# A change to a kernel

A Trainium2 kernel in raw Bass. Each change is traced through the code before it is run; then its result is given, and at the end why.

## The inputs

From the reference program:

~~~python
D_MODEL = 1024
BATCH = 1
SEQ = 512
DEPTH = 1
MEM_LEN = 256
MLA_HEADS = 8
MLA_Q_RANK = 384
MLA_KV_RANK = 256
MLA_NOPE = 64
MLA_ROPE = 32
MLA_V = 64
Q_BLOCK = 128
RET_HEADS = 4
RET_DK = 128
RET_DV = 128
RET_CHUNK = 128
MIX_WIDTH = MLA_HEADS * MLA_V + RET_HEADS * RET_DV
IN_WIDTHS = (MLA_Q_RANK, MLA_KV_RANK, MLA_ROPE,
             RET_HEADS * RET_DK, RET_HEADS * RET_DK, RET_HEADS * RET_DV, RET_HEADS * RET_DV)
IN_WIDTH = sum(IN_WIDTHS)
IN_SPLITS = tuple(int(s) for s in np.cumsum(IN_WIDTHS)[:-1])
X_HEADS = 4
X_HEAD_DIM = D_MODEL // X_HEADS
PEER_KEYS = 128
PEER_EXPERTS = PEER_KEYS * PEER_KEYS
PEER_HEADS = 8
PEER_TOPK = 16
PEER_DKEY = 256
PEER_BLOCK = 128
ROPE_BASE = 10000.0
EPS = 1e-6
NEG = -1e30
kernel_name = "hymba_mla_retention_peer_block"
_drawn_inputs = setup_inputs
def setup_inputs(seed: int = 0) -> dict:
    key = jax.random.key(seed)
    ks = jax.random.split(key, 24)
    f32 = jnp.float32
    def nrm(k, shape, scale):
        return jax.random.normal(k, shape, f32) * scale
    def gain(k, shape):
        return 1.0 + 0.02 * jax.random.normal(k, shape, f32)
    L = DEPTH
    return {
        "x": nrm(ks[0], (BATCH, SEQ, D_MODEL), 1.0),
        "mem": nrm(ks[1], (BATCH, MEM_LEN, D_MODEL), 1.0),
        "g_mix": gain(ks[2], (L, D_MODEL)),
        "w_in": nrm(ks[3], (L, D_MODEL, IN_WIDTH), D_MODEL ** -0.5),
        "g_q_lora": gain(ks[4], (L, MLA_Q_RANK)),
        "w_uq": nrm(ks[5], (L, MLA_Q_RANK, MLA_HEADS * (MLA_NOPE + MLA_ROPE)), MLA_Q_RANK ** -0.5),
        "g_kv_lora": gain(ks[6], (L, MLA_KV_RANK)),
        "w_ukv": nrm(ks[7], (L, MLA_KV_RANK, MLA_HEADS * (MLA_NOPE + MLA_V)), MLA_KV_RANK ** -0.5),
        "g_ret_gn": gain(ks[8], (L, RET_HEADS * RET_DV)),
        "w_o": nrm(ks[9], (L, MIX_WIDTH, D_MODEL), MIX_WIDTH ** -0.5),
        "g_xattn": gain(ks[10], (L, D_MODEL)),
        "g_mem": gain(ks[11], (L, D_MODEL)),
        "w_xq": nrm(ks[12], (L, D_MODEL, D_MODEL), D_MODEL ** -0.5),
        "w_xkv": nrm(ks[13], (L, D_MODEL, 2 * D_MODEL), D_MODEL ** -0.5),
        "w_xo": nrm(ks[14], (L, D_MODEL, D_MODEL), D_MODEL ** -0.5),
        "g_ffn": gain(ks[15], (L, D_MODEL)),
        "w_pq": nrm(ks[16], (L, D_MODEL, PEER_HEADS * PEER_DKEY), D_MODEL ** -0.5),
        "sub_keys": nrm(ks[17], (L, 2, PEER_KEYS, PEER_DKEY // 2), (PEER_DKEY // 2) ** -0.5),
        "u_experts": nrm(ks[18], (L, PEER_EXPERTS, D_MODEL), D_MODEL ** -0.5),
        "v_experts": nrm(ks[19], (L, PEER_EXPERTS, D_MODEL), PEER_HEADS ** -0.5),
        "g_final": gain(ks[20], (D_MODEL,)),
    }
def setup_inputs(seed=0):
    import zlib
    import numpy as np
    out = dict(_drawn_inputs(seed))
    spreads = {}
    factors = {'g_q_lora': 6.967,
     'g_kv_lora': 5.881,
     'g_ret_gn': 3.401,
     'g_xattn': 6.751,
     'g_mem': 5.644,
     'g_final': 8.702,
     'g_ffn': 8.0}
    for name, (base, spread) in spreads.items():
        noise = np.random.default_rng([zlib.crc32(name.encode()), seed]).standard_normal(out[name].shape)
        drawn = base * np.exp(spread * noise) if base else spread * noise
        out[name] = __import__('jax').numpy.asarray(drawn.astype(out[name].dtype))
    for name, factor in factors.items():
        out[name] = (out[name] * factor).astype(out[name].dtype)
    return out
~~~

## The kernel

This version passes the check below. Parts that the changes do not touch are left out, as marked.

~~~python
from contextlib import ExitStack
import numpy as np
import concourse.bass as bass
from concourse import mybir
P = 128
ALU = mybir.AluOpType
ACT = mybir.ActivationFunctionType
AX = mybir.AxisListType
F32 = mybir.dt.float32
U32 = mybir.dt.uint32
SEQ, D = 512, 1024
NBLK = SEQ // P
GROUPS = ((0,), (1,), (2, 3))
GMAX = max(len(g) for g in GROUPS)
DC = D // P
H, NOPE, ROPE, VD = 8, 64, 32, 64
QK = NOPE + ROPE
QR, KVR = 384, 256
RH, RD = 4, 128
MEM = 256
MT = MEM // P
XH, XD = 4, 256
PH, KEYS, TOPK = 8, 128, 16
CW = 256
W_SLOTS = 4
ROWS = 12
UNROLL = 3
BANKS = 5
SUM_BANK = 6
HEAD_STEPS = 2 * TOPK + 1
DVE_ROWS = TOPK + TOPK // 2
PE_ROWS = TOPK // 2
DIAGS = 8
EARLY = 4
LAG = 2
SCRATCH = 4544
EPS = 1e-6
NEG = -1e30
LOW = -3.0e38
MLA_SCALE = QK ** -0.5
X_SCALE = XD ** -0.5
CONST = {}
_at = 0
for _name, _n in (("ident", P), ("causal", P), ("ret_mask", P), ("iota", TOPK), ("key_decay", RH),
                  ("zeta", RH), ("xi", RH), ("xi2", RH), ("eps", 1), ("ret_cos", NBLK * 64),
                  ("ret_sin", NBLK * 64), ("mla_cos", NBLK * 16), ("mla_sin", NBLK * 16)):
    CONST[_name] = (_at, _at + _n)
    _at += _n
CONST_W = _at
GAINS = {"g_mix": DC, "g_mem": DC, "g_xattn": DC, "g_ffn": DC, "g_q_lora": QR // P, "g_kv_lora": KVR // P,
         "g_ret_gn": RH * RD // P}
def constants():
    f = np.float32
    c = np.zeros((P, CONST_W), f)
    def put(name, value):
        a, b = CONST[name]
        c[:, a:b] = value
    i = np.arange(P)
    put("ident", np.eye(P, dtype=f))
    put("causal", np.where(i[None, :] <= i[:, None], f(0), f(NEG)))
    put("ret_mask", np.where(i[None, :] >= i[:, None], f(1), f(0)))
    put("iota", np.arange(TOPK, dtype=f)[None, :])
    gamma = 1.0 - 2.0 ** (-5.0 - np.arange(RH))
    scale = RD ** -0.5
    put("key_decay", scale * gamma[None, :] ** -(i[:, None] + 1.0))
    put("zeta", scale * gamma[None, :] ** (P - 1.0 - i[:, None]))
    put("xi", gamma[None, :] ** (i[:, None] + 1.0))
    put("xi2", gamma[None, :] ** (2 * (i[:, None] + 1.0)))
    put("eps", EPS)
    pos = np.arange(SEQ, dtype=f)
    for name, dim in (("ret", RD), ("mla", ROPE)):
        inv = f(1) / (f(10000.0) ** (np.arange(0, dim, 2, dtype=f) / f(dim)))
        ang = (pos[:, None] * inv[None, :]).astype(f).reshape(NBLK, P, dim // 2).transpose(1, 0, 2)
        put(name + "_cos", np.cos(ang).reshape(P, -1))
        put(name + "_sin", np.sin(ang).reshape(P, -1))
    return c
def chunk_list():
    out = []
    for g in range(len(GROUPS)):
        out += [(g, "in", c) for c in range(3)] + [(g, "uq", 0), (g, "uq", 1), (g, "ukv", 0)]
        if g == 0:
            for h in range(XH):
                out += [(g, "xk", h), (g, "xv", h)]
        for h in range(RH):
            out += [(g, "qk", h), (g, "vg", h)]
        out += [(g, "o", c) for c in range(4)]
        out += [(g, "xq", h) for h in range(XH)] + [(g, "xo", c) for c in range(4)]
        out += [(g, "pq", h) for h in range(PH)]
    return out
def norm_list():
    out = []
    for g, blocks in enumerate(GROUPS):
        out += [("mix", b) for b in blocks]
        if g == 0:
            out += [("mem", m) for m in range(MT)]
        out += [("x", b) for b in blocks] + [("ffn", b) for b in blocks]
    return out + [("fin", b) for b in range(NBLK)]
def nth(item, b, items):
    blocks = next(g for g in GROUPS if b in g)
    return items * blocks[0] + item * len(blocks) + b - blocks[0] + 1
SHARES = {"mla": 1.0, "ret": 2.0, "add": 1.3, "x": 2.0, "choose": 0.67}
assert UNROLL * 2 * TOPK % ROWS == 0
class Head:
    def __init__(self, at, turn=0):
        self.at, self.turn = at, turn
    def times(self, per_head, more):
        return self.turn * (UNROLL * per_head) + (self.at * per_head + more)
    def slot(self, row):
        return (self.at * 2 * TOPK + row) % ROWS
    def landed(self, row):
        return self.turn * (16 * UNROLL * 2 * TOPK // ROWS) + 16 * ((self.at * 2 * TOPK + row) // ROWS + 1)
def in_loops(eng, first, last, body):
    turns = (last - first) // UNROLL
    if turns > 1:
        with eng.Fori(0, turns) as turn:
            for u in range(UNROLL):
                body(Head(first + u, turn))
        first += turns * UNROLL
    for n in range(first, last):
        body(Head(n))
def step_plan():
    plan = {}
    places = []
    for g, blocks in enumerate(GROUPS):
        nb = len(blocks)
        kinds = (["mla"] * (H * nb) + ["ret"] * (RH * nb) + ["add"] * 4 + ["x"] * (XH * nb) + ["add"] * 4
                 + ["choose"] * (3 * PH * nb))
        places.append([(g, i, SHARES[k] * (nb if k == "add" else 1)) for i, k in enumerate(kinds)])
        for i in range(len(kinds)):
            plan[(g, i)] = range(0)
    for g, blocks in enumerate(GROUPS):
        chosen = 3 * PH * len(blocks)
        where = places[g][-chosen + 3 * len(blocks):]
        heads = PH * len(blocks)
        if g + 1 < len(GROUPS):
            where = where + places[g + 1][:-3 * PH * len(GROUPS[g + 1])]
        else:
            heads = EARLY
        total = heads * HEAD_STEPS
        first = blocks[0] * PH * HEAD_STEPS
        whole, seen, done = sum(w for *_, w in where), 0.0, 0
        for gg, i, w in where:
# ... lines 143 to 148 left out
    def __init__(self, sem):
        self.sem, self.n = sem, 0
class Tile:
    def __init__(self, ap, full, free, use):
        self.ap, self.full, self.free = ap, (full, use), (free, use)
def build_trunk(nc, t, out, consts):
# ... lines 155 to 158 left out
    plan = step_plan()
    loop_from = GROUPS[-1][0] * PH + EARLY
    with ExitStack() as ctx:
        def sb(name, shape, dt=F32):
            return ctx.enter_context(nc.sbuf_tensor(name, shape, dt))
        def sem(name):
            return ctx.enter_context(nc.semaphore(name))
        banks = [ctx.enter_context(nc.psum_tensor(f"bank{k}", [P, 512], F32)) for k in range(8)]
# ... lines 167 to 175 left out
        r_state = sb("r_state", [P, RH, RD])
        xk = sb("xk", [P, 2 * XH, MEM])
        xv = sb("xv", [P, MT, D])
        sk = sb("sk", [P, 2, KEYS])
# ... lines 180 to 206 left out
        def cut(*shape):
            n = int(np.prod(shape))
            ap = scratch[:, at[0]:at[0] + n]
            at[0] += n
            assert at[0] <= SCRATCH
            names = "abc"[:len(shape)]
            if len(shape) == 1:
                return ap
            return ap.rearrange(f"p ({' '.join(names)}) -> p {' '.join(names)}",
                                **dict(zip(names, shape)))
# ... lines 217 to 247 left out
        def const(name):
            a, b = CONST[name]
            return cst[:, a:b]
# ... lines 251 to 267 left out
        lora_std = Signal(sem("lora_std"))
        lora_normed = Signal(sem("lora_normed"))
        q_roped = Signal(sem("q_roped"))
        k_joined = Signal(sem("k_joined"))
        mla_top = Signal(sem("mla_top"))
        mla_out = Signal(sem("mla_out"))
        ret_roped = Signal(sem("ret_roped"))
        ret_exp = Signal(sem("ret_exp"))
        ret_gated = Signal(sem("ret_gated"))
        ret_kz_ready = Signal(sem("ret_kz_ready"))
        ret_s_ready = Signal(sem("ret_s_ready"))
        r_ready = Signal(sem("r_ready"))
        gn_var = Signal(sem("gn_var"))
        gn_std = Signal(sem("gn_std"))
        mixed = Signal(sem("mixed"))
        mix_added = Signal(sem("mix_added"))
        x_top = Signal(sem("x_top"))
        x_out = Signal(sem("x_out"))
        x_added = Signal(sem("x_added"))
        best_ready = Signal(sem("best_ready"))
        soft_ready = Signal(sem("soft_ready"))
        expert_ready = Signal(sem("expert_ready"))
        stage_step = sem("stage_step")
        dve_used = sem("dve_used")
        pe_used = sem("pe_used")
        diag_ready = sem("diag_ready")
        sum_taken = Signal(sem("sum_taken"))
        row_claimed = sem("row_claimed")
        gelu_ready = sem("gelu_ready")
        weights_ready = sem("weights_ready")
        t_ready = Signal(sem("t_ready"))
        out_ready = Signal(sem("out_ready"))
        tiles = {}
        uses = [0] * 8
        turn = [0]
        chunk_freed = {}
        def tile(*name):
            return tiles[name]
        block = ctx.enter_context(nc.Block())
        @block.tensor
        def _(pe):
            def open_tile(name, long_lived=False):
                if long_lived:
                    k = BANKS
                else:
                    k = turn[0] % BANKS
                    turn[0] += 1
                if uses[k]:
                    pe.wait_ge(bank_free[k], uses[k])
                uses[k] += 1
                tiles[name] = Tile(banks[k], bank_full[k], bank_free[k], uses[k])
                return tiles[name]
            def expert_step(head, step, start=False, stop=False):
                k = step - TOPK - 1
                if k < 0 or k % 2 == 0:
                    return
                s = head.slot(TOPK + k)
                pe.wait_ge(diag_ready, head.times(PE_ROWS, k // 2 + 1))
                pe.wait_ge(row_in[s], head.landed(TOPK + k))
                for i in range(2):
                    ins = pe.matmul(banks[SUM_BANK + i][:, :], diag[:, k // 2, :],
                                    rows[:, s, i * 512:(i + 1) * 512], start=start, stop=stop)
                ins.then_inc(pe_used, 1)
            place = [0]
            later = []
            def experts(steps):
                for at_step in steps:
                    n, step = divmod(at_step, HEAD_STEPS)
                    start = n % PH == 0 and step == TOPK + 2
                    if start and n:
                        pe.wait_ge(sum_taken.sem, n // PH)
                    expert_step(Head(n), step, start, n % PH == PH - 1 and step == 2 * TOPK)
            def hook(g):
                experts(later)
                later[:] = plan[(g, place[0])]
                place[0] = place[0] + 1 if (g, place[0] + 1) in plan else 0
            def turn_over(tl, src, n, rows_out=P):
                for i in range(n):
                    ins = pe.transpose(tl.ap[0:rows_out, i * P:(i + 1) * P], src(i), ident)
                ins.then_inc(tl.full[0], 1)
            def weights(g, kind, n):
                no = chunk_no[(g, kind, n)]
                slot, use = no % W_SLOTS, no // W_SLOTS
                pe.wait_ge(w_in_slot[slot], 32 * (use + 1))
                return w_ring[:, slot, :].rearrange("p (c n) -> p c n", c=DC)
            def release(g, kind, n, tl):
                chunk_freed[(g, kind, n)] = tl.full
            def left_operand(kind, blocks, done, value):
                for j, b in enumerate(blocks):
                    pe.wait_ge(done.sem, value(b))
                    for i in range(2):
                        tl = open_tile((kind, b, i))
                        turn_over(tl, lambda c: mix[:, j, (4 * i + c) * P:(4 * i + c + 1) * P], 4)
            def rows_product(g, kind, n, width, blocks, tag, src):
                w = weights(g, kind, n)
                for j, b in enumerate(blocks):
                    if n == 0:
                        pe.wait_ge(*tile(src, b, 1).free)
                    tl = open_tile((tag, n, b))
                    for c in range(DC):
                        ins = pe.matmul(tl.ap[:, 0:width], a_t[:, c, j * P:(j + 1) * P], w[:, c, 0:width],
                                        start=c == 0, stop=c == DC - 1)
                    ins.then_inc(tl.full[0], 1)
                release(g, kind, n, tl)
            def columns_product(g, kind, n, blocks, tag, src):
                w = weights(g, kind, n)
                if n == 0:
                    for b in blocks:
                        pe.wait_ge(*tile(src, b, 1).free)
                for i in range(2):
                    tl = open_tile((tag, n, i))
                    for c in range(DC):
                        ins = pe.matmul(tl.ap[:, 0:len(blocks) * P], w[:, c, i * P:(i + 1) * P],
                                        a_t[:, c, 0:len(blocks) * P], start=c == 0, stop=c == DC - 1)
                    ins.then_inc(tl.full[0], 1)
                release(g, kind, n, tl)
            def memory_product(n):
                h = n // 2
                if n == 0:
                    for m in range(MT):
                        pe.wait_ge(*tile("mem_t", m, 1).free)
                if n % 2 == 0:
                    w = weights(0, "xk", h)
                    for i in range(2):
                        tl = open_tile(("xk", h, i))
                        for c in range(DC):
                            ins = pe.matmul(tl.ap[:, 0:MEM], w[:, c, i * P:(i + 1) * P], mem_t[:, c, :],
                                            start=c == 0, stop=c == DC - 1)
                        ins.then_inc(tl.full[0], 1)
                    release(0, "xk", h, tl)
                else:
                    w = weights(0, "xv", h)
                    for m in range(MT):
                        tl = open_tile(("xv", h, m))
                        for c in range(DC):
                            ins = pe.matmul(tl.ap[:, 0:CW], mem_t[:, c, m * P:(m + 1) * P], w[:, c, :],
                                            start=c == 0, stop=c == DC - 1)
                        ins.then_inc(tl.full[0], 1)
                    release(0, "xv", h, tl)
            pe.wait_ge(const_in, 16)
            for g, blocks in enumerate(GROUPS):
                if g == 0:
                    pe.wait_ge(sub_in, 16)
                    tl = open_tile(("sk",))
                    turn_over(tl, lambda p: rows[:, 1, p * P:(p + 1) * P], 2)
                left_operand("mix_t", blocks, normed, lambda b: norm_no[("mix", b)] + 1)
                for c in range(3):
                    rows_product(g, "in", c, CW if c < 2 else QR + KVR + ROPE - 2 * CW, blocks, "mp", "mix_t")
                if g == 0:
                    for m in range(MT):
                        pe.wait_ge(normed.sem, norm_no[("mem", m)] + 1)
                        for i in range(2):
                            tl = open_tile(("mem_t", m, i))
                            turn_over(tl, lambda c: mem_rows[:, m, (4 * i + c) * P:(4 * i + c + 1) * P], 4)
                for j, b in enumerate(blocks):
                    pe.wait_ge(lora_normed.sem, b + 1)
                    for i, n in ((0, 3), (1, 2)):
                        tl = open_tile(("lora_t", b, i))
                        turn_over(tl, lambda c: mp[:, j, (3 * i + c) * P:(3 * i + c + 1) * P], n)
                    for i in range(2):
                        no = chunk_no[(g, "uq", i)]
                        pe.wait_ge(w_in_slot[no % W_SLOTS], 32 * (no // W_SLOTS + 1))
                        w = w_ring[:, no % W_SLOTS, 0:3 * 384].rearrange("p (c n) -> p c n", c=3)
                        if i == 0:
                            pe.wait_ge(*tile("lora_t", b, 0).free)
                        tl = open_tile(("q", b, i))
                        for c in range(3):
                            ins = pe.matmul(tl.ap[:, 0:384], lora_t[:, c, :], w[:, c, :], start=c == 0, stop=c == 2)
                        ins.then_inc(tl.full[0], 1)
                        release(g, "uq", i, tl)
                    no = chunk_no[(g, "ukv", 0)]
                    pe.wait_ge(w_in_slot[no % W_SLOTS], 32 * (no // W_SLOTS + 1))
                    w = w_ring[:, no % W_SLOTS, :].rearrange("p (c n) -> p c n", c=2)
                    pe.wait_ge(*tile("lora_t", b, 1).free)
                    for i in range(2):
                        tl = open_tile(("kv", b, i))
                        for c in range(2):
                            ins = pe.matmul(tl.ap[:, :], lora_t[:, 3 + c, :], w[:, c, i * 512:(i + 1) * 512],
                                            start=c == 0, stop=c == 1)
                        ins.then_inc(tl.full[0], 1)
                    release(g, "ukv", 0, tl)
                    pe.wait_ge(k_joined.sem, b + 1)
                    for i in range(2):
                        tl = open_tile(("k_t", b, i))
                        turn_over(tl, lambda c: k_cat[:, 4 * i + c, :], 4, QK)
                    pe.wait_ge(q_roped.sem, b + 1)
                    for i in range(2):
                        tl = open_tile(("q_t", b, i))
                        turn_over(tl, lambda c: q_cat[:, 4 * i + c, :], 4, QK)
                    to = open_tile(("o", b), long_lived=True)
                    for h in range(H + LAG):
                        if h < H:
                            if h % 4 == 0:
                                pe.wait_ge(*tile("k_t", b, h // 4).free)
                                pe.wait_ge(*tile("q_t", b, h // 4).free)
                            tl = open_tile(("s", b, h))
                            pe.matmul(tl.ap[:, 0:(b + 1) * P], q_t[0:QK, h, :], k_mla[:, h, 0:(b + 1) * P],
                                      start=True, stop=True).then_inc(tl.full[0], 1)
                        if h >= LAG:
                            i = h - LAG
                            pe.wait_ge(*tile("s", b, i).free)
                            tl = open_tile(("p_t", b, i))
                            turn_over(tl, lambda c: probs[:, i % (LAG + 1), c * P:(c + 1) * P], b + 1)
                            pe.wait_ge(*tl.free)
                            for c in range(b + 1):
                                ins = pe.matmul(to.ap[:, i * VD:(i + 1) * VD], probs_t[:, i % 2, c * P:(c + 1) * P],
                                                v_mla[:, c, i, :], start=c == 0, stop=c == b)
                            if i == H - 1:
                                ins.then_inc(to.full[0], 1)
                        if g == 0 and h < 2 * XH:
                            memory_product(h)
                        if h < H:
                            hook(g)
                items = [(h, b) for h in range(RH) for b in blocks]
                for n in range(len(items) + 2):
                    if n < len(items):
                        h, b = items[n]
                        j = b - blocks[0]
                        tl = open_tile(("r", h, b))
                        for half, kind in enumerate(("qk", "vg")):
                            w = weights(g, kind, h)
                            for c in range(DC):
                                ins = pe.matmul(tl.ap[:, half * CW:(half + 1) * CW], a_t[:, c, j * P:(j + 1) * P],
                                                w[:, c, :], start=c == 0, stop=c == DC - 1)
                            release(g, kind, h, tl)
                        ins.then_inc(tl.full[0], 1)
                    if 1 <= n <= len(items):
                        h, b = items[n - 1]
                        k = (n - 1) % 3
                        pe.wait_ge(ret_roped.sem, nth(h, b, RH))
                        tl = open_tile(("r_t", h, b))
                        turn_over(tl, lambda i: ret_qk[:, k, i * RD:(i + 1) * RD], 2)
                    if n >= 2:
                        h, b = items[n - 2]
                        k = (n - 2) % 3
                        pe.wait_ge(ret_s_ready.sem, nth(h, b, RH))
                        tl = open_tile(("r_o", h, b))
                        ins = pe.matmul(tl.ap[:, 0:RD], ret_s[:, k, :], ret_in[:, k, 2 * RD:3 * RD],
                                        start=True, stop=b == 0)
                        if b:
                            pe.wait_ge(r_ready.sem, r_count(h, b - 1))
                            ins = pe.matmul(tl.ap[:, 0:RD], ret_qk_t[:, k, 0:RD], r_state[:, h, :],
                                            start=False, stop=True)
                        ins.then_inc(tl.full[0], 1)
                        if b < NBLK - 1:
                            pe.wait_ge(ret_kz_ready.sem, nth(h, b, RH))
                            tl = open_tile(("r_kv", h, b))
                            pe.matmul(tl.ap[:, 0:RD], ret_kz[:, k, :], ret_in[:, k, 2 * RD:3 * RD],
                                      start=True, stop=True).then_inc(tl.full[0], 1)
                    if 1 <= n <= len(items):
                        h, b = items[n - 1]
                        k = (n - 1) % 3
                        pe.wait_ge(*tile("r_t", h, b).free)
                        tl = open_tile(("r_s", h, b))
                        pe.matmul(tl.ap[:, 0:P], ret_qk_t[:, k, RD:2 * RD], ret_qk_t[:, k, 0:RD],
                                  start=True, stop=True).then_inc(tl.full[0], 1)
                    if n < len(items):
                        hook(g)
                left_operand("out_t", blocks, mixed, lambda b: b + 1)
                for c in range(4):
                    rows_product(g, "o", c, CW, blocks, "wo", "out_t")
                    hook(g)
                left_operand("x_t", blocks, normed, lambda b: norm_no[("x", b)] + 1)
                items = [(h, b) for h in range(XH) for b in blocks]
                for n in range(len(items) + LAG):
                    if n < len(items):
                        h, b = items[n]
                        j = b - blocks[0]
                        if j == 0:
                            columns_product(g, "xq", h, blocks, ("xq", g), "x_t")
                            pe.wait_ge(*tile(("xq", g), h, 0).free)
                            pe.wait_ge(*tile(("xq", g), h, 1).free)
                        tl = open_tile(("xs", h, b))
                        for i in range(2):
                            ins = pe.matmul(tl.ap[:, 0:MEM], xq_t[:, h % 2, i, j * P:(j + 1) * P], xk[:, 2 * h + i, :],
                                            start=i == 0, stop=i == 1)
                        ins.then_inc(tl.full[0], 1)
                    if n >= LAG:
                        i = n - LAG
                        h, b = items[i]
                        pe.wait_ge(*tile("xs", h, b).free)
                        tl = open_tile(("xp_t", h, b))
                        turn_over(tl, lambda c: probs[:, i % (LAG + 1), c * P:(c + 1) * P], MT)
                        pe.wait_ge(*tl.free)
                        tl = open_tile(("xo", h, b))
# ... lines 553 to 556 left out
                    if n < len(items):
                        hook(g)
                left_operand("xo_t", blocks, x_out, lambda b: nth(XH - 1, b, XH))
                for c in range(4):
                    rows_product(g, "xo", c, CW, blocks, "wxo", "xo_t")
                    hook(g)
                left_operand("f_t", blocks, normed, lambda b: norm_no[("ffn", b)] + 1)
                for h in range(PH + 1):
                    if h < PH:
                        columns_product(g, "pq", h, blocks, ("pq", g), "f_t")
                    if h >= 1:
                        for i in range(2):
                            pe.wait_ge(*tile(("pq", g), h - 1, i).free)
                        for j, b in enumerate(blocks):
# ... lines 571 to 576 left out
                            for _ in range(3):
                                hook(g)
            experts(later)
            for b in GROUPS[-1]:
                first, last = max(loop_from, b * PH), (b + 1) * PH - 1
                if first % PH == 0:
                    experts(range(first * HEAD_STEPS, (first + 1) * HEAD_STEPS))
                    first += 1
                def head_steps(head):
                    for step in range(HEAD_STEPS):
                        expert_step(head, step)
                in_loops(pe, first, last, head_steps)
                experts(range(last * HEAD_STEPS, (last + 1) * HEAD_STEPS))
        @block.sync
        def _(sp):
            def rows_of(gain):
                return gain.rearrange("(a n) -> a n", a=1)
            sp.dma_start(h_sb[:, 0, :], t["x"][0, 0:P, :]).then_inc(x_in[0], 16)
            sp.dma_start(cst[:, :], consts).then_inc(const_in, 16)
            def gain(name):
                n = list(GAINS).index(name)
                sp.dma_start(g_cols[:, n, 0:GAINS[name]], t[name][0].rearrange("(c p) -> p c", p=P),
                             allow_slow_non_contiguous=True).then_inc(gains_in, 16)
# ... lines 600 to 650 left out
        def _(act):
            def link(ins, sig=act_step):
                ins.then_inc(sig.sem, 1)
                sig.n += 1
                act.wait_ge(sig.sem, sig.n)
            def empty(tl, dst, src):
                nc.scalar.activation(dst, src, ACT.Copy).then_inc(tl.free[0], 1)
                act.wait_ge(*tl.free)
            def square_root(kind, b, src, junk):
                n = norm_no[(kind, b)]
                link(nc.scalar.activation(junk, src, ACT.Square, accum_out=ssq[:, n:n + 1]))
                link(nc.scalar.activation(std[:, n:n + 1], ssq[:, n:n + 1], ACT.Sqrt, bias=eps, scale=1.0 / D),
                     std_ready)
            def empty_scaled(tl, dst, n, gain, first):
                g_no = list(GAINS).index(gain)
                for c in range(n):
                    ins = nc.scalar.activation(dst[:, c, :], tl.ap[:, c * P:(c + 1) * P], ACT.Copy,
                                               scale=g_cols[:, g_no, first + c:first + c + 1])
                    if c < n - 1:
                        ins.then_inc(act_step.sem, 1)
                        act_step.n += 1
                ins.then_inc(tl.free[0], 1)
                act.wait_ge(*tl.free)
            def left_operand(kind, blocks, gain=None):
                for j, b in enumerate(blocks):
                    for i in range(2):
                        tl = tile(kind, b, i)
                        act.wait_ge(*tl.full)
                        dst = a_t[:, 4 * i:4 * i + 4, j * P:(j + 1) * P]
                        if gain is None or (gain == "g_ret_gn" and i == 0):
                            empty(tl, dst, tl.ap[:, :].rearrange("p (c n) -> p c n", c=4))
                        else:
                            empty_scaled(tl, dst, 4, gain, 0 if gain == "g_ret_gn" else 4 * i)
            def expert_step(head, step):
                k = step - TOPK - 1
                if step == TOPK:
                    act.wait_ge(dve_used, head.times(DVE_ROWS, DVE_ROWS + TOPK))
                    nc.scalar.activation(acts[:, :], dots[:, :], ACT.Gelu).then_inc(gelu_ready, 1)
                    act.wait_ge(gelu_ready, head.times(1, 1))
                    act.wait_ge(weights_ready, head.times(1, 1))
                elif k >= 0 and k % 2 == 1:
                    act.wait_ge(pe_used, head.times(PE_ROWS, k // 2 + 1))
                    nc.scalar.activation(diag[:, k // 2, :], ident, ACT.Copy, scale=pick_w[:, k:k + 1])\
                        .then_inc(diag_ready, 1)
            place = [0]
            def hook(g):
                for at_step in plan[(g, place[0])]:
                    n, step = divmod(at_step, HEAD_STEPS)
                    expert_step(Head(n), step)
                place[0] = place[0] + 1 if (g, place[0] + 1) in plan else 0
            act.wait_ge(const_in, 16)
            for g, blocks in enumerate(GROUPS):
                nb = len(blocks)
                for j, b in enumerate(blocks):
                    act.wait_ge(x_in[b], 16)
                    if g:
                        act.wait_ge(*tile("f_t", GROUPS[g - 1][-1], 1).full)
                    square_root("mix", b, h_sb[:, b, :], mix[:, j, :])
                if g == 0:
                    act.wait_ge(mem_in, 16 * MT)
                    for m in range(MT):
                        square_root("mem", m, mem_rows[:, m, :], rows[:, 0, :])
                    act.wait_ge(*tile("sk").full)
                    empty(tile("sk"), sk[:, :, :], tile("sk").ap[:, 0:2 * P].rearrange("p (c n) -> p c n", c=2))
                if g == 0:
                    act.wait_ge(gains_in, 16 * len(GAINS))
                left_operand("mix_t", blocks, "g_mix")
                if g:
                    act.wait_ge(expert_ready.sem, nth(PH - 1, GROUPS[g - 1][-1], PH))
                for c in range(3):
                    for j, b in enumerate(blocks):
                        tl = tile("mp", c, b)
                        w = min(CW, QR + KVR + ROPE - c * CW)
                        act.wait_ge(*tl.full)
                        empty(tl, mp[:, j, c * CW:c * CW + w], tl.ap[:, 0:w])
                if g == 0:
                    for m in range(MT):
                        for i in range(2):
                            tl = tile("mem_t", m, i)
                            act.wait_ge(*tl.full)
                            empty_scaled(tl, mem_t[:, 4 * i:4 * i + 4, m * P:(m + 1) * P], 4, "g_mem", 4 * i)
                for j, b in enumerate(blocks):
                    if b:
                        act.wait_ge(q_roped.sem, b)
                    link(nc.scalar.activation(probs[:, 0, 0:QR], mp[:, j, 0:QR], ACT.Square,
                                              accum_out=lora[:, 0, 0:1]))
                    link(nc.scalar.activation(probs[:, 0, 0:KVR], mp[:, j, QR:QR + KVR], ACT.Square,
                                              accum_out=lora[:, 1, 0:1]))
                    link(nc.scalar.activation(lora[:, 0, 1:2], lora[:, 0, 0:1], ACT.Sqrt, bias=eps, scale=1.0 / QR))
                    link(nc.scalar.activation(lora[:, 1, 1:2], lora[:, 1, 0:1], ACT.Sqrt, bias=eps, scale=1.0 / KVR),
                         lora_std)
                    for i, n in ((0, 3), (1, 2)):
                        tl = tile("lora_t", b, i)
                        act.wait_ge(*tl.full)
                        empty_scaled(tl, lora_t[:, 3 * i:3 * i + n, :], n, "g_kv_lora" if i else "g_q_lora", 0)
                    for i in range(2):
                        tl = tile("q", b, i)
                        act.wait_ge(*tl.full)
                        empty(tl, q_cat[:, 4 * i:4 * i + 4, :], tl.ap[:, 0:4 * QK].rearrange("p (c n) -> p c n", c=4))
                    for i in range(2):
                        tl = tile("kv", b, i)
                        kv = tl.ap[:, :].rearrange("p (c n) -> p c n", c=4)
                        act.wait_ge(*tl.full)
                        link(nc.scalar.activation(k_cat[:, 4 * i:4 * i + 4, 0:NOPE], kv[:, :, 0:NOPE], ACT.Copy))
                        empty(tl, v_mla[:, b, 4 * i:4 * i + 4, :], kv[:, :, NOPE:NOPE + VD])
                    for i in range(2):
                        tl = tile("k_t", b, i)
                        act.wait_ge(*tl.full)
                        empty(tl, k_mla[:, 4 * i:4 * i + 4, b * P:(b + 1) * P],
                              tl.ap[0:QK, :].rearrange("p (c n) -> p c n", c=4))
                    for i in range(2):
                        tl = tile("q_t", b, i)
                        act.wait_ge(*tl.full)
                        empty(tl, q_t[0:QK, 4 * i:4 * i + 4, :], tl.ap[0:QK, :].rearrange("p (c n) -> p c n", c=4))
                    if b:
                        act.wait_ge(mla_out.sem, b)
                    for h in range(H + LAG):
                        if h < H:
                            tl = tile("s", b, h)
                            act.wait_ge(mla_top.sem, b * H + h + 1)
                            nc.scalar.activation(probs[:, h % (LAG + 1), 0:(b + 1) * P], tl.ap[:, 0:(b + 1) * P],
                                                 ACT.Exp, bias=top[:, h % (LAG + 1):h % (LAG + 1) + 1],
                                                 scale=MLA_SCALE, accum_out=den[:, h:h + 1]).then_inc(tl.free[0], 1)
                            act.wait_ge(*tl.free)
                        if h >= LAG:
                            i = h - LAG
                            tl = tile("p_t", b, i)
                            act.wait_ge(*tl.full)
                            empty(tl, probs_t[:, i % 2, 0:(b + 1) * P], tl.ap[:, 0:(b + 1) * P])
                        if g == 0 and h < 2 * XH:
                            for i in range(2):
                                tl = tile("xk" if h % 2 == 0 else "xv", h // 2, i)
                                act.wait_ge(*tl.full)
                                if h % 2 == 0:
                                    empty(tl, xk[:, h + i, :], tl.ap[:, 0:MEM])
                                else:
                                    empty(tl, xv[:, i, h // 2 * XD:(h // 2 + 1) * XD], tl.ap[:, 0:XD])
                        if h < H:
                            hook(g)
                act.wait_ge(mla_out.sem, blocks[-1] + 1)
                items = [(h, b) for h in range(RH) for b in blocks]
                for n in range(len(items) + 1):
                    if n < len(items):
                        h, b = items[n]
                        k = n % 3
                        tl = tile("r", h, b)
                        act.wait_ge(*tl.full)
                        if n >= 3:
                            act.wait_ge(ret_gated.sem, nth(*items[n - 3], RH))
                        empty(tl, ret_in[:, k, :], tl.ap[:, :])
                        if n >= 1:
                            act.wait_ge(ret_gated.sem, nth(*items[n - 1], RH))
                        link(nc.scalar.activation(ret_e, ret_in[:, k, 3 * RD:], ACT.Exp, scale=-1.0), ret_exp)
                    if n >= 1:
                        h, b = items[n - 1]
                        k = (n - 1) % 3
                        act.wait_ge(ret_roped.sem, nth(h, b, RH))
                        z = CONST["zeta"][0] + h
                        link(nc.scalar.activation(ret_kz[:, k, :], ret_qk[:, k, RD:], ACT.Copy,
                                                  scale=cst[:, z:z + 1]), ret_kz_ready)
                        tl = tile("r_t", h, b)
                        act.wait_ge(*tl.full)
                        empty(tl, ret_qk_t[:, k, :], tl.ap[:, 0:2 * RD])
                    if n < len(items):
                        hook(g)
                for j, b in enumerate(blocks):
                    act.wait_ge(gn_var.sem, b + 1)
                    link(nc.scalar.activation(gn_s[:, 1, :], gn_s[:, 0, :], ACT.Sqrt, bias=eps), gn_std)
                left_operand("out_t", blocks, "g_ret_gn")
                for c in range(4):
                    hook(g)
                for j, b in enumerate(blocks):
                    act.wait_ge(mix_added.sem, nth(3, b, 4))
                    act.wait_ge(*tile("out_t", b, 1).full)
                    square_root("x", b, h_sb[:, b, :], mix[:, j, :])
                left_operand("x_t", blocks, "g_xattn")
                items = [(h, b) for h in range(XH) for b in blocks]
                for n in range(len(items) + LAG):
                    if n < len(items):
                        h, b = items[n]
                        if b == blocks[0]:
                            for i in range(2):
                                tl = tile(("xq", g), h, i)
                                act.wait_ge(*tl.full)
                                empty(tl, xq_t[:, h % 2, i, 0:nb * P], tl.ap[:, 0:nb * P])
                        tl = tile("xs", h, b)
                        k = n % (LAG + 1)
                        act.wait_ge(x_top.sem, nth(h, b, XH))
                        nc.scalar.activation(probs[:, k, 0:MEM], tl.ap[:, 0:MEM], ACT.Exp, bias=top[:, k:k + 1],
                                             scale=X_SCALE, accum_out=den[:, k:k + 1]).then_inc(tl.free[0], 1)
                        act.wait_ge(*tl.free)
                    if n >= LAG:
                        h, b = items[n - LAG]
                        tl = tile("xp_t", h, b)
                        act.wait_ge(*tl.full)
                        empty(tl, probs_t[:, (n - LAG) % 2, 0:MEM], tl.ap[:, 0:MEM])
                        act.wait_ge(x_out.sem, nth(h, b, XH))
                    if n < len(items):
                        hook(g)
                left_operand("xo_t", blocks)
                for c in range(4):
                    hook(g)
                for j, b in enumerate(blocks):
                    act.wait_ge(x_added.sem, nth(3, b, 4))
                    act.wait_ge(*tile("xo_t", b, 1).full)
# ... lines 856 to 871 left out
            def head_steps(head):
                for step in range(HEAD_STEPS):
                    expert_step(head, step)
            in_loops(act, loop_from, NBLK * PH, head_steps)
# ... lines 876 to 879 left out
        def _(dve):
            def link(ins, sig=dve_step, hold=True):
                ins.then_inc(sig.sem, 1)
                sig.n += 1
                if hold:
                    dve.wait_ge(sig.sem, sig.n)
            def last_read(ins, tl):
                ins.then_inc(tl.free[0], 1)
                dve.wait_ge(*tl.free)
            def spread(ap, *shape):
                return ap.to_broadcast([P, *shape])
            def norm(kind, b, src, dst, gain=None):
                n = norm_no[(kind, b)]
                dve.wait_ge(std_ready.sem, n + 1)
                link(nc.vector.reciprocal(rstd[:, n:n + 1], std[:, n:n + 1]))
                if gain is None:
                    ins = nc.vector.tensor_scalar(dst, src, rstd[:, n:n + 1], None, ALU.mult)
                else:
                    ins = nc.vector.scalar_tensor_tensor(dst, src, rstd[:, n:n + 1], gain, ALU.mult, ALU.mult)
                ins.then_inc(normed.sem, 1)
                dve.wait_ge(normed.sem, n + 1)
            def rotate(x, dst, cos, sin, n, half, sig):
                a = rot_a[:, 0:n * 2 * half].rearrange("p (n t f) -> p n t f", n=n, t=2)
                b = rot_b[:, 0:n * 2 * half].rearrange("p (n t f) -> p n t f", n=n, t=2)
                c4 = cos.unsqueeze(1).unsqueeze(1).to_broadcast([P, n, 2, half])
                s4 = sin.unsqueeze(1).unsqueeze(1).to_broadcast([P, n, 2, half])
                link(nc.vector.tensor_tensor(a, x, c4, ALU.mult), hold=False)
                link(nc.vector.tensor_tensor(b, x, s4, ALU.mult))
                link(nc.vector.tensor_tensor(dst[:, :, 0, :], a[:, :, 0, :], b[:, :, 1, :], ALU.subtract))
                link(nc.vector.tensor_tensor(dst[:, :, 1, :], b[:, :, 0, :], a[:, :, 1, :], ALU.add), sig)
            def add_product(g, tag, blocks, sig):
                for c in range(4):
                    for b in blocks:
                        tl = tile(tag, c, b)
                        dve.wait_ge(*tl.full)
                        hb = h_sb[:, b, c * CW:(c + 1) * CW]
                        last_read(nc.vector.tensor_tensor(hb, hb, tl.ap[:, 0:CW], ALU.add), tl)
                        dve.sem_inc(sig.sem, 1)
                        sig.n += 1
                    hook(g)
            def expert_step(head, b, step):
# ... lines 921 to 926 left out
                elif step == TOPK:
                    dve.wait_ge(gelu_ready, head.times(1, 1))
                    if not (isinstance(head.turn, int) and head.at == 0):
                        dve.wait_ge(diag_ready, head.times(PE_ROWS, 0))
                    if isinstance(head.turn, int):
# ... lines 932 to 944 left out
            def hook(g):
                for at_step in plan[(g, place[0])]:
                    n, step = divmod(at_step, HEAD_STEPS)
                    if step == 0 and n % PH == 0:
                        expert_tokens(n // PH)
                    expert_step(Head(n), n // PH, step)
                place[0] = place[0] + 1 if (g, place[0] + 1) in plan else 0
            def take_sum(b):
                dve.wait_ge(pe_used, PE_ROWS + (b + 1) * PH * PE_ROWS)
                for i in range(2):
                    hb = h_sb[:, b, i * 512:(i + 1) * 512]
                    link(nc.vector.tensor_tensor(hb, hb, banks[SUM_BANK + i][:, :], ALU.add),
                         sum_taken if i else dve_step)
            def expert_tokens(b):
                if b:
                    take_sum(b - 1)
                else:
                    dve.wait_ge(g_rows_in, 16)
                n = norm_no[("ffn", b)]
                link(nc.vector.scalar_tensor_tensor(t_cur[:, :], h_sb[:, b, :], rstd[:, n:n + 1], g_rows[:, :],
                                                    ALU.mult, ALU.mult), t_ready)
# ... lines 966 to 1011 left out
            dve.wait_ge(const_in, 16)
            for g, blocks in enumerate(GROUPS):
                nb = len(blocks)
                for j, b in enumerate(blocks):
# ... lines 1016 to 1114 left out
                for j, b in enumerate(blocks):
                    dve.wait_ge(*tile("x_t", b, 1).full)
                items = [(h, b) for h in range(XH) for b in blocks]
                for n in range(len(items) + LAG):
                    if n < len(items):
# ... lines 1120 to 1141 left out
                for h in range(PH):
                    for b in blocks:
                        choose(g, h, b)
                        hook(g)
            for b in GROUPS[-1]:
                if b * PH >= loop_from:
                    expert_tokens(b)
                def head_steps(head):
                    for step in range(HEAD_STEPS):
                        expert_step(head, b, step)
                in_loops(dve, max(loop_from, b * PH), (b + 1) * PH, head_steps)
# ... lines 1153 to 1158 left out
        def _(pool):
            def slot_free(head, row):
                at, old = divmod(head.at * 2 * TOPK + row - ROWS, 2 * TOPK)
                before = Head(at, head.turn)
                if old < TOPK:
                    pool.wait_ge(dve_used, before.times(DVE_ROWS, DVE_ROWS + old + 1))
                elif old % 2 == 0:
                    pool.wait_ge(dve_used, before.times(DVE_ROWS, DVE_ROWS + TOPK + (old - TOPK) // 2 + 1))
                else:
                    pool.wait_ge(pe_used, before.times(PE_ROWS, PE_ROWS + (old - TOPK) // 2 + 1))
            def gathers(head):
# ... lines 1170 to 1173 left out
                for kind, (stage, table) in enumerate(((stage_u, t["u_experts"]), (stage_v, t["v_experts"]))):
                    nc.gpsimd.tensor_copy(stage[:, :], picks).then_inc(stage_step, 1)
                    pool.wait_ge(stage_step, head.times(2, kind + 1))
                    for k in range(TOPK):
# ... lines 1178 to 1181 left out
                        nc.gpsimd.indirect_dma_start(
                            rows[:, s, :], None, table[0],
                            bass.IndirectOffsetOnAxis(ap=stage[:, k:k + 1], axis=0)).then_inc(row_in[s], 16)
            for blocks in GROUPS:
                for j, b in enumerate(blocks):
                    def chosen_gathers(head):
                        nb = len(blocks)
                        pool.wait_ge(expert_ready.sem, head.times(nb, blocks[0] * PH + j + 1 - b * PH * nb))
                        gathers(head)
                    in_loops(pool, b * PH, (b + 1) * PH, chosen_gathers)
def r_count(h, b):
    n = 0
    for blocks in GROUPS:
        for hh in range(RH):
            for bb in blocks:
                if bb < NBLK - 1:
                    n += 1
                    if (hh, bb) == (h, b):
                        return n
    raise ValueError
_INS = ["x", "mem", "g_mix", "w_in", "g_q_lora", "w_uq", "g_kv_lora", "w_ukv", "g_ret_gn", "w_o", "g_xattn", "g_mem",
        "w_xq", "w_xkv", "w_xo", "g_ffn", "w_pq", "sub_keys", "u_experts", "v_experts", "g_final"]
def kernel(**inputs):
# ... lines 1205 to 1208 left out
    for name in _INS:
        a = np.ascontiguousarray(inputs[name])
        arrays[f"in_{name}"] = a
        t[name] = nc.dram_tensor(f"in_{name}", a.shape, mybir.dt.from_np(a.dtype), kind="ExternalInput").ap()
    arrays["in_consts"] = constants()
    consts = nc.dram_tensor("in_consts", (P, CONST_W), F32, kind="ExternalInput").ap()
    out = nc.dram_tensor("out_0", (1, SEQ, D), F32, kind="ExternalOutput").ap()
# ... lines 1216 to 1219 left out
~~~

## The check

Each version is built for the chip and then run in the instruction-level simulator with its race detector on. The run must end, and the outputs must be finite and agree with the reference within bounds. A version can fail by a data race, a semaphore race, a deadlock, NaN or inf, wrong values, a read of memory that it has not written, or a refusal by the build. The simulator fills memory that was never written with NaN and refuses most reads of bytes that still belong to an earlier tile.

## Change 1, to the kernel above

~~~diff
--- before.py
+++ after.py
@@ -10,7 +10,7 @@
 U32 = mybir.dt.uint32
 SEQ, D = 512, 1024
 NBLK = SEQ // P
-GROUPS = ((0,), (1,), (2, 3))
+GROUPS = ((0, 1), (2, 3))
 GMAX = max(len(g) for g in GROUPS)
 DC = D // P
 H, NOPE, ROPE, VD = 8, 64, 32, 64
@@ -474,7 +474,7 @@
                                                 v_mla[:, c, i, :], start=c == 0, stop=c == b)
                             if i == H - 1:
                                 ins.then_inc(to.full[0], 1)
-                        if g == 0 and h < 2 * XH:
+                        if g == 0 and j == 0 and h < 2 * XH:
                             memory_product(h)
                         if h < H:
                             hook(g)
@@ -777,7 +777,7 @@
                             tl = tile("p_t", b, i)
                             act.wait_ge(*tl.full)
                             empty(tl, probs_t[:, i % 2, 0:(b + 1) * P], tl.ap[:, 0:(b + 1) * P])
-                        if g == 0 and h < 2 * XH:
+                        if g == 0 and j == 0 and h < 2 * XH:
                             for i in range(2):
                                 tl = tile("xk" if h % 2 == 0 else "xv", h // 2, i)
                                 act.wait_ge(*tl.full)
~~~

### Trace

1. The diff, hunk by hunk.
 - `GROUPS` goes from three groups to `((0, 1), (2, 3))`. It feeds `chunk_list`, `norm_list`, `nth`, `step_plan`, `r_count`, `loop_from`, and every `for j, b in enumerate(blocks)`. Group 0 now has nb = 2. The third copy of each weight chunk disappears.
 - TensorE: `memory_product(h)` runs only for j == 0. It touches chunks xk/xv, the `w_ring` slots, `mem_t` and the rotating banks 0-4.
 - ScalarE: the emptying of the ("xk"/"xv", h // 2, i) tiles gets the same guard and writes `xk` and `xv`.

2. Sizes and counts. `GMAX` was 2 and stays 2. `loop_from` = 2*8 + 4 = 20, unchanged. For block 3, `nth(h, 3, 4)` = 4*2 + 2h + 2, as before. For group 0, `nth(h, b, 4)` = 2h + b + 1, matching the (h, b) item order with blocks (0, 1). The gather wait for block 1, head 8 is 2*8 + 0 + 2 - 16 = 2, the second choice made; head 15 gives 16. These close.

3. Do the guards pair up? In both engines' loops j is the block index, and at h = 0..7 of block 0 TensorE opens two tiles and ScalarE empties two. Block 1 does neither. Without the guard each memory product would be made twice; with it each is made once. The pairing closes through the matching `j == 0`.

4. Weight ring, the numbers. `chunk_list` for g = 0 gives in 0-2 = numbers 0, 1, 2; uq0 = 3; uq1 = 4; ukv = 5; xk0 = 6; xv0 = 7; xk1 = 8; xv1 = 9. With `W_SLOTS = 4`: uq0 is in slot 3, uq1 in slot 0, ukv in slot 1, xk0 in slot 2, xv0 in slot 3, xk1 in slot 0, xv1 in slot 1.
 So xv0 replaces uq0. Is uq0 finished when block 0 asks for xv0?

5. Uses of uq0. Inside `for j, b in enumerate(blocks)` the "uq" matmuls read `w_ring[:, no % W_SLOTS, 0:3 * 384]` for each block. The same body then runs the head loop containing `memory_product(h)`. TensorE's program is therefore: uq0, uq1, ukv for block 0; heads 0..9 of block 0 with memory products 0..7; only then uq0, uq1, ukv for block 1.
 In the earlier version group 0 had one block, so uq0 was finished before the memory products. In group (2, 3) both blocks finish before the next chunks, qk and vg, are asked for.

6. The release. `release(g, "uq", i, tl)` sets `chunk_freed[(g, kind, n)] = tl.full`, keyed without the block, so block 1's call overwrites block 0's. Tile ("q", 1, 0) becomes the recorded release of uq0. The tensor function is traced before the others, since ScalarE's code calls `tile("q", b, i)` on entries that TensorE's `open_tile` fills; the dictionary thus holds block 1's value by the time the loader's function is traced. `load_chunk` is left out; `chunk_freed` is the only printed record of when a slot may be refilled.

7. Running it by hand. Chunks 0-3 fill slots 0-3. Chunks 4, 5 and 6 follow the releases of in0, in1 and in2, whose last tiles are the ("mp", c, 1) products, all before the block loop. At h = 0 `memory_product(0)` waits for slot 2 at 32*(6 // 4 + 1) = 64, which can arrive.
 At h = 1 `memory_product(1)` calls `weights(0, "xv", 0)`: slot 3, use 1, `pe.wait_ge(w_in_slot[3], 64)`. Chunk 3 gave 32. The other 32 come from loading xv0, which must wait for ("q", 1, 0) full. That increment comes from a TensorE matmul after block 0's whole head loop, behind the waiting instruction in the same stream. The loader waits for TensorE and TensorE waits for the loader.

8. Could an earlier release avoid this? If the loader refilled slot 3 without block 1's release, block 1's `pe.wait_ge(w_in_slot[3], 32)` would already be met and its q product would read xv0 in place of uq0. That would be a race or wrong values, so no pass follows either way. uq1 in slot 0 and ukv in slot 1 are caught likewise by xk1 and xv1.

9. Remaining places. `step_plan` now spreads 16 heads from group 0 over later places; it is partly left out, as are `choose` and `gathers`, so nothing is settled there. The bank order up to the stall matches between TensorE and ScalarE: sk, mix_t, mp, mem_t, then in block 0 lora_t, q, kv, k_t, q_t, and s, xk, s. No earlier failure appears in the printed lines.

10. Weighing. The ring cycle of step 7 is met in block 0 of group 0, at the second memory product, on every schedule in which the slot's refill honours `chunk_freed`. No wait can break it. The forecast is a deadlock, with the overwritten uq weights of step 8 as the less likely alternative.

Verdict before the run: it deadlocks (chance of passing: 3 in 100).

### Result

The version deadlocked.

~~~text
DeadlockException: Deadlock detected!
simulate(): machine quiescent with 9 timeline(s) still parked — deadlock:
  Core 0: PE waits for SP, SP waits for PE.
  The program has branches, so an instruction said to be still to come may never run.
  Core 0: PE is stuck at I-232 (EventSemaphore, just before kernel.py:403): w_in_slot3 (Sem112) is 32 and must be >= 64. SP I-3759 (DMACopy, kernel.py:630) would add 16, but SP is stuck at it; 35 more instructions would add to it.
  Core 0: SP is stuck at I-3759 (DMACopy, kernel.py:630): bank_full4 (Sem130) is 5 and must be >= 12. PE I-240 (Matmult, kernel.py:403) would add 1, but comes 8 instructions after I-232, where PE is stuck; 76 more instructions would add to it.
  Core 0: PL is stuck at I-14778 (FusedRegOps, just before kernel.py:1175): expert_ready (Sem167) is 0 and must be >= 1. DVE I-6552 (TensorScalarPtr, kernel.py:1008) would add 1, but comes 353 instructions after I-5935, where DVE is stuck; 31 more instructions would add to it.
  Core 0: ACT is stuck at I-4126 (Activation, kernel.py:657): bank_full4 (Sem130) is 5 and must be >= 6. PE I-240 (Matmult, kernel.py:403) would add 1, but comes 8 instructions after I-232, where PE is stuck; 76 more instructions would add to it.
  Core 0: DVE is stuck at I-5935 (TensorTensor, kernel.py:1040): bank_full1 (Sem127) is 6 and
~~~

## Trying a fix

Step 7 found this cycle: PE needs `w_in_slot3` at 64, has 32; SP needs `bank_full4` at 12, has 5. The message is cut in DVE's line. Both guards must select the group's last block, whose projections precede its memory products.

~~~diff
--- before.py
+++ after.py
@@ -475,5 +475,5 @@
                             if i == H - 1:
                                 ins.then_inc(to.full[0], 1)
-                        if g == 0 and j == 0 and h < 2 * XH:
+                        if g == 0 and j == len(blocks) - 1 and h < 2 * XH:
                             memory_product(h)
                         if h < H:
@@ -778,5 +778,5 @@
                             act.wait_ge(*tl.full)
                             empty(tl, probs_t[:, i % 2, 0:(b + 1) * P], tl.ap[:, 0:(b + 1) * P])
-                        if g == 0 and j == 0 and h < 2 * XH:
+                        if g == 0 and j == len(blocks) - 1 and h < 2 * XH:
                             for i in range(2):
                                 tl = tile("xk" if h % 2 == 0 else "xv", h // 2, i)
~~~

With block 1 chosen, uq0, uq1 and ukv see their last use before `memory_product(1)` asks for slot 3, and ScalarE empties the tiles in matching order. The new risk lies later: 16 expert heads now span the second group's attention, so `take_sum(0)` may wait there for a TensorE step that `later` holds back one hook. Left-out DVE lines decide that; a pass is likelier than not. Chance of passing: 62 in 100.

The patched version deadlocked.

~~~text
DeadlockException: Deadlock detected!
simulate(): machine quiescent with 9 timeline(s) still parked — deadlock:
  Core 0: PE waits for DVE, DVE waits for PE.
  The program has branches, so an instruction said to be still to come may never run.
  Core 0: PE is stuck at I-2180 (EventSemaphore, just before kernel.py:505): ret_s_ready (Sem156) is 9 and must be >= 10. DVE I-7989 (EventSemaphore, just before kernel.py:906) would add 1, but comes 29 instructions after I-7951, where DVE is stuck; 6 more instructions would add to it.
  Core 0: DVE is stuck at I-7951 (TensorTensor, kernel.py:956): pe_used (Sem170) is 71 and must be >= 72. PE I-2190 (Matmult, kernel.py:328) would add 1, but comes 7 instructions after I-2180, where PE is stuck; 168 more instructions would add to it.
[cut]
~~~

### A second try, on top of the first

The first fault is gone; another it hid shows. DVE, line 956 in `take_sum(0)`, needs `pe_used` at 72 = 8 + 64 and has 71. PE, at line 505, needs `ret_s_ready` at 10, which DVE adds after that hook. The missing `Matmult` lies in `later`, which PE runs one hook late, behind that wait. Change 1's `GROUPS` set this off: 16 heads now run through the second group's trunk, so block 0's last step and block 1's first share a hook. At 33 steps a head, `add` hooks likely hold 14 steps, beyond the 12 `ROWS`, and could stall likewise. PE must run long hooks' steps at once; short hooks may keep the delay, since a row slot returns after 12 steps. The message is cut after DVE's line.

~~~diff
--- before.py
+++ after.py
@@ -341,4 +341,7 @@
                 experts(later)
                 later[:] = plan[(g, place[0])]
+                if len(later) > ROWS // 2:
+                    experts(later)
+                    later[:] = []
                 place[0] = place[0] + 1 if (g, place[0] + 1) in plan else 0
             def turn_over(tl, src, n, rows_out=P):
~~~

The retention, addition and cross-attention hooks should exceed six steps, so TensorE issues head 7's last product before the next `ret_s_ready` wait, and `pe_used` can reach 72. Step order is unchanged. The risk is that TensorE now waits inside such a hook for ScalarE, VectorE and the gathers, whose way there must need no later TensorE work; the printed loops meet this, but the left-out VectorE lines and the storage for 16 pending heads remain unproved. Chance of passing: 69 in 100.

The patched version passed the check.

The run confirms that both stalls are gone in the check; the patched version was not run on a chip. "PE must run long hooks' steps at once" is too strong: the message asks only for head 7's held-back product. That one hook holds both steps, and the slot stall at 14 steps, rest on left-out plan lines. The patch gives up TensorE's delay in every hook above six steps; a shorter boundary hook could still stall.

## Why change 1 failed

A slot refills only after its recorded last reader, so the chunk that refills it may not be awaited ahead of that reader in TensorE's own stream. The code and the message give this rule; one block in group 0 protected the passing kernel.

Second rule: work that TensorE holds back must not lie behind a wait on an engine that is itself waiting for that work. Before the change `take_sum(0)` came in the second group's choosing, with at least three hooks between it and the last place that `where` gives to block 0's steps.

A chip would hang too: the Trainium skill's hang guide lists unsatisfiable semaphore waits as a cause (not run).

The trace in hindsight. Step 7 decided the first fault: "slot 3, use 1, `pe.wait_ge(w_in_slot[3], 64)`" with SP behind ("q", 1, 0); bank 4's twelfth use is that tile.

One side remark is false. Step 1 says "The third copy of each weight chunk disappears"; xk and xv are added only under `if g == 0`, so they had one copy before and after. Nothing rests on it.

Step 6 inferred the loader's wait from `chunk_freed`, since `load_chunk` is left out; SP's printed wait confirms it. That also settles step 8's alternative of overwritten uq weights: SP held the refill back.

Step 9 left the expert schedule open. The first try's run showed a second deadlock there, and the patched version passed.

To carry over. When a loop over blocks grows to more passes around a shared weight ring, check that no chunk requested inside one pass reuses a slot whose recorded last reader sits in a later pass of the same engine's stream. Then check where work that one engine defers now falls against the waits of the engines that need it.
